# A change to a kernel

A Trainium2 kernel in Tile. Each change is traced through the code before it is run; then its result is given, and at the end why.

## The reference

~~~python
import jax, jax.numpy as jnp
from jax import lax
import numpy as np
D_MODEL = 1024
BATCH = 1
SEQ = 1024
DEPTH = 1
POOL_WINDOWS = (2, 4, 8, 16)
POOL_WIDTH = D_MODEL // 2
POOL_GROUP = POOL_WIDTH // len(POOL_WINDOWS)
N_HEADS = 8
QK_NOPE = 64
QK_ROPE = 32
QK_HEAD = QK_NOPE + QK_ROPE
V_HEAD = 64
ATTN_WIDTH = N_HEADS * V_HEAD
Q_LORA = D_MODEL // 4
KV_LORA = D_MODEL // 8
MIX_WIDTH = POOL_WIDTH + ATTN_WIDTH
IN_SPLITS = (POOL_WIDTH, POOL_WIDTH, Q_LORA, KV_LORA, QK_ROPE, ATTN_WIDTH)
IN_WIDTH = sum(IN_SPLITS)
ROPE_THETA = 10000.0
Q_BLOCK = 128
EPS = 1e-6
kernel_name = "hybrid_pool_mla_adaln_encoder_layer"
def rmsnorm(x, g):
    xf = x.astype(jnp.float32)
    r = lax.rsqrt(jnp.mean(xf * xf, axis=-1, keepdims=True) + EPS)
    return (xf * r).astype(x.dtype) * g
def rope_tables(positions):
    inv = ROPE_THETA ** (-jnp.arange(0, QK_ROPE, 2, dtype=jnp.float32) / QK_ROPE)
    ang = positions.astype(jnp.float32)[..., None] * inv
    return jnp.cos(ang)[:, :, None, :], jnp.sin(ang)[:, :, None, :]
def apply_rope(x, cos, sin):
    x1, x2 = jnp.split(x, 2, axis=-1)
    cos = cos.astype(x.dtype)
    sin = sin.astype(x.dtype)
    return jnp.concatenate([x1 * cos - x2 * sin, x2 * cos + x1 * sin], axis=-1)
def multiscale_pool(u, pool_w, pool_scale):
    B, S, P = u.shape
    uf = u.astype(jnp.float32)
    cs = jnp.concatenate([jnp.zeros((B, 1, P), jnp.float32), jnp.cumsum(uf, axis=1)], axis=1)
    t = jnp.arange(S)
    outs = []
    for gi, w in enumerate(POOL_WINDOWS):
        lo = jnp.clip(t - w // 2, 0, S)
        hi = jnp.clip(t + (w - w // 2), 0, S)
        csg = cs[..., gi * POOL_GROUP:(gi + 1) * POOL_GROUP]
        cnt = (hi - lo).astype(jnp.float32)[None, :, None]
        mean = (jnp.take(csg, hi, axis=1) - jnp.take(csg, lo, axis=1)) / cnt
        diff = (mean - uf[..., gi * POOL_GROUP:(gi + 1) * POOL_GROUP]).astype(u.dtype)
        outs.append(jnp.einsum('bsc,cd->bsd', diff, pool_w[gi]))
    return jnp.concatenate(outs, axis=-1) * pool_scale
def latent_attention(q_lat, kv_lat, k_rope_raw, cos, sin, g_q_lat, w_uq, g_kv_lat, w_ukv, g_qnorm, g_knorm):
    B, S, _ = q_lat.shape
    q = jnp.einsum('bsr,rd->bsd', rmsnorm(q_lat, g_q_lat), w_uq).reshape(B, S, N_HEADS, QK_HEAD)
    kv = jnp.einsum('bsr,rd->bsd', rmsnorm(kv_lat, g_kv_lat), w_ukv).reshape(B, S, N_HEADS, QK_NOPE + V_HEAD)
    k_nope, v = kv[..., :QK_NOPE], kv[..., QK_NOPE:]
    k_rope = jnp.broadcast_to(k_rope_raw[:, :, None, :], (B, S, N_HEADS, QK_ROPE))
    k = jnp.concatenate([k_nope, k_rope], axis=-1)
    q = rmsnorm(q, g_qnorm)
    k = rmsnorm(k, g_knorm)
    q = jnp.concatenate([q[..., :QK_NOPE], apply_rope(q[..., QK_NOPE:], cos, sin)], axis=-1)
    k = jnp.concatenate([k[..., :QK_NOPE], apply_rope(k[..., QK_NOPE:], cos, sin)], axis=-1)
    scale = QK_HEAD ** -0.5
    nblk = S // Q_BLOCK
    qb = q.reshape(B, nblk, Q_BLOCK, N_HEADS, QK_HEAD).transpose(1, 0, 2, 3, 4)
    def attend(qblk):
        s = jnp.einsum('bqhd,bkhd->bhqk', qblk, k, preferred_element_type=jnp.float32) * scale
        p = jax.nn.softmax(s, axis=-1)
        return jnp.einsum('bhqk,bkhd->bqhd', p.astype(v.dtype), v)
    o = lax.map(attend, qb)
    return o.transpose(1, 0, 2, 3, 4).reshape(B, S, ATTN_WIDTH)
def setup_inputs(seed: int = 0) -> dict:
    key = jax.random.key(seed)
    ks = jax.random.split(key, 20)
    L, D = DEPTH, D_MODEL
    nrm = lambda k, shape, fan: jax.random.normal(k, shape, jnp.float32) * fan ** -0.5
    gain = lambda k, shape: 1.0 + 0.05 * jax.random.normal(k, shape, jnp.float32)
    return {
        "x": jax.random.normal(ks[0], (BATCH, SEQ, D), jnp.float32),
        "c": jax.random.normal(ks[1], (BATCH, D), jnp.float32),
        "positions": jnp.tile(jnp.arange(SEQ, dtype=jnp.int32)[None, :], (BATCH, 1)),
        "ada_w": nrm(ks[2], (L, D, 3 * D), D) * 0.5,
        "ada_b": 0.02 * jax.random.normal(ks[3], (L, 3 * D), jnp.float32),
        "norm_g": gain(ks[4], (L, D)),
        "w_in": nrm(ks[5], (L, D, IN_WIDTH), D),
        "pool_w": nrm(ks[6], (L, len(POOL_WINDOWS), POOL_GROUP, POOL_GROUP), POOL_GROUP),
        "pool_scale": gain(ks[7], (L, POOL_WIDTH)),
        "g_q_lat": gain(ks[8], (L, Q_LORA)),
        "w_uq": nrm(ks[9], (L, Q_LORA, N_HEADS * QK_HEAD), Q_LORA),
        "g_kv_lat": gain(ks[10], (L, KV_LORA)),
        "w_ukv": nrm(ks[11], (L, KV_LORA, N_HEADS * (QK_NOPE + V_HEAD)), KV_LORA),
        "g_qnorm": gain(ks[12], (L, QK_HEAD)),
        "g_knorm": gain(ks[13], (L, QK_HEAD)),
        "w_out": nrm(ks[14], (L, MIX_WIDTH, D), MIX_WIDTH),
    }
def reference(x, c, positions, ada_w, ada_b, norm_g, w_in, pool_w, pool_scale, g_q_lat, w_uq,
              g_kv_lat, w_ukv, g_qnorm, g_knorm, w_out):
    cos, sin = rope_tables(positions)
    offs = list(np.cumsum(IN_SPLITS)[:-1])
    h = x
    c_act = jax.nn.silu(c)
    for l in range(DEPTH):
        mod = jnp.einsum('bd,de->be', c_act, ada_w[l]) + ada_b[l]
        shift, scale, gate = jnp.split(mod, 3, axis=-1)
        xn = rmsnorm(h, norm_g[l]) * (1.0 + scale[:, None, :]) + shift[:, None, :]
        proj = jnp.einsum('bsd,de->bse', xn, w_in[l])
        u_pool, g_pool, q_lat, kv_lat, k_rope_raw, g_attn = jnp.split(proj, offs, axis=-1)
        y_pool = multiscale_pool(u_pool, pool_w[l], pool_scale[l]) * jax.nn.silu(g_pool)
        y_attn = latent_attention(q_lat, kv_lat, k_rope_raw, cos, sin, g_q_lat[l], w_uq[l],
                                  g_kv_lat[l], w_ukv[l], g_qnorm[l], g_knorm[l]) * jax.nn.silu(g_attn)
        y = jnp.einsum('bsm,md->bsd', jnp.concatenate([y_pool, y_attn], axis=-1), w_out[l])
        h = h + gate[:, None, :] * y
    return h
_drawn_inputs = setup_inputs
def setup_inputs(seed=0):
    import zlib
    import numpy as np
    out = dict(_drawn_inputs(seed))
    spreads = {}
    factors = {'ada_b': 5.407,
     'norm_g': 5.913,
     'pool_scale': 8.0,
     'g_q_lat': 8.0,
     'w_uq': 4.902,
     'g_kv_lat': 8.0,
     'g_qnorm': 8.0,
     'g_knorm': 8.0}
    for name, (base, spread) in spreads.items():
        noise = np.random.default_rng([zlib.crc32(name.encode()), seed]).standard_normal(out[name].shape)
        drawn = base * np.exp(spread * noise) if base else spread * noise
        out[name] = __import__('jax').numpy.asarray(drawn.astype(out[name].dtype))
    for name, factor in factors.items():
        out[name] = (out[name] * factor).astype(out[name].dtype)
    return out
~~~

## The kernel

This version passes the check below. Parts that the changes do not touch are left out, as marked.

~~~python
from contextlib import ExitStack
import concourse.bass as bass
import concourse.tile as tile
from concourse import mybir
from concourse._compat import with_exitstack
from concourse.masks import make_identity
F32 = mybir.dt.float32
F32R = mybir.dt.float32r
F16 = mybir.dt.float16
I32 = mybir.dt.int32
AF = mybir.ActivationFunctionType
ALU = mybir.AluOpType
AX = mybir.AxisListType
PSUM = bass.MemoryType.PSUM
P = 128
S = 1024
D = 1024
NK = 8
H = 8
LAT = 416
HD = 96
HW = 97
VW = 130
EPS = 1e-6
WINDOWS = (2, 4, 8, 16)
MAGIC = 12582912.0
TWO_PI_PARTS = (6.28125, 0.001934051513671875, 1.255422830581665e-06, 2.430839973754928e-10)
INV_2PI = 0.15915494309189535
GC = 384
XH = 6
XS = (0, 1)
YX = (1, 2)
SMK = 0
SQ = 512
TBK = 4
YS = (8, 9, 10, 11, 12, 13)
NF = 6
LAG = 6
RR = (2,)
RSP = (1, 2, 3, 4)
RSL = ()
YT = (4, 5)
AF0 = (1,)
AFL = (2, 6)
ON = 2
GTG = ("xl5", "xh6", "xl6", "xh7")
RT = ("xh4", "xl4", "xh5", "xh1")
LN2 = 0.6931471805599453
SM_AB, SM_NG, SM_GL, SM_PS, SM_INV, SM_EDGE, SM_N = 0, 24, 32, 35, 39, 55, 119
@with_exitstack
def body(ctx, tc, small, cond, xT, ada_sc, ada_sh, ada_gt, w_lat, w_fm, pool_w, w_uq, w_ukv, gains, pos, w_out, out):
    nc = tc.nc
    V, A, G, T, SY = nc.vector, nc.scalar, nc.gpsimd, nc.tensor, nc.sync
    def f32(ap):
        return ap.bitcast(F32)
    cp = ctx.enter_context(tc.tile_pool(name="const", bufs=1))
    wp = ctx.enter_context(tc.tile_pool(name="wring", bufs=2))
    xp = ctx.enter_context(tc.tile_pool(name="xsplit", bufs=1))
    def const(shape, name, dt=F32):
        return cp.tile(shape, dt, tag=name, name=name)
    sm = const([P, SM_N], "small")
    adab_s = sm[:, SM_AB:SM_AB + 24]
    ng_s = sm[:, SM_NG:SM_NG + 8]
    glat_s = sm[:, SM_GL:SM_GL + 3]
    ps_s = sm[:, SM_PS:SM_PS + 4]
    inv_s = sm[:, SM_INV:SM_INV + 16]
    edge_s = sm[:, SM_EDGE:SM_EDGE + 64]
    ident = const([P, P], "ident")
    make_identity(nc, ident)
    identr = const([P, P], "identr", F32R)
    V.tensor_copy(identr, ident)
    ones = const([P, P], "ones")
    V.memset(ones, 1.0)
    ebias = const([P, 1], "ebias")
    V.memset(ebias, 6.0 * LN2)
    ab1 = const([P, NK], "ab1")
    a_col = const([P, NK], "a_col")
    shift = const([P, NK], "shift")
    gate = const([P, NK], "gate")
    rstd = const([P, NK], "rstd")
    rb = const([P, S], "rb")
    bias_fm = const([P, 12], "bias_fm")
    vsc = const([P, 1], "vsc")
    ksc = const([P, 1], "ksc")
    esc = const([P, 1], "esc")
    nesc = const([P, 1], "nesc")
    xh = [xp.tile([P, S], F32R, tag=f"xh{k}", name=f"xh{k}") for k in range(NK)]
    xl = [xp.tile([P, S], F32R, tag=f"xl{k}", name=f"xl{k}") for k in range(NK)]
    def mod_col(dst, w, cb):
        V.scalar_tensor_tensor(w, w, 1.0, cb, ALU.mult, ALU.mult, accum_out=dst)
    def rsqrt0(y, v):
        V.tensor_scalar(y.bitcast(I32), v.bitcast(I32), 1, None, ALU.logical_shift_right)
        V.tensor_scalar(y.bitcast(I32), y.bitcast(I32), -1.0, 1597463007.0, ALU.mult, ALU.add)
    def rsqrt_(tmp, dst, ssq, n, d):
        v, t = tmp[:, 0, :n], tmp[:, 1, :n]
        V.tensor_scalar(v, ssq, 1.0 / d, EPS, ALU.mult, ALU.add)
        rsqrt0(dst, v)
        for _ in range(3):
            V.tensor_tensor(t, dst, dst, ALU.mult)
            V.scalar_tensor_tensor(t, t, -0.5, v, ALU.mult, ALU.mult)
            V.scalar_tensor_tensor(dst, t, 1.5, dst, ALU.add, ALU.mult)
    pre = ctx.enter_context(ExitStack())
    bank = pre.enter_context(tc.tile_pool(name="psB", bufs=7, space=PSUM))
    smallp = pre.enter_context(tc.tile_pool(name="psC", bufs=1, space=PSUM))
    def bk(name):
        return bank.tile([P, 512], F32, tag="b", name=name)
    def sbk(name):
        return smallp.tile([P, 512], F32, tag="sm", name=name)
    fm_ps = {}
    def fm_weights(i):
        raw = wp.tile([P, NK, P], F32, tag="raw", name=f"fraw{i}")
        SY.dma_start(raw, w_fm[i])
        hi = wp.tile([P, NK, P], F32R, tag="whi", name=f"whi{i}")
        lo = wp.tile([P, NK, P], F32R, tag="wlo", name=f"wlo{i}")
        for k in range(NK):
            ak = a_col[:, k:k + 1]
            A.activation(hi[:, k, :], raw[:, k, :], AF.Copy, scale=ak)
            V.scalar_tensor_tensor(lo[:, k, :], raw[:, k, :], ak, f32(hi[:, k, :]), ALU.mult, ALU.subtract)
        return raw, hi, lo
    def fm_bias(i, pb):
        G.tensor_tensor(pb, pb, shift.unsqueeze(2).broadcast_to([P, NK, P]), ALU.mult)
        for n in (4, 2, 1):
            G.tensor_tensor(pb[:, :n], pb[:, :n], pb[:, n:2 * n], ALU.add)
        psb = sbk(f"psb{i}")
        T.matmul(psb[:, 0:1], pb[:, 0, :], ones[:, 0:1], start=True, stop=True)
        V.tensor_copy(bias_fm[:, i:i + 1], psb[:, 0:1])
    def fm_mm(i, hi, lo, k0=0, k1=NK):
        if k0 == 0:
            fm_ps[i] = [bk(f"fps{i}_{n}") for n in range(2)]
        ps = fm_ps[i]
        for k in range(k0, k1):
            for j, (w, x_) in enumerate(((hi, xh), (hi, xl), (lo, xh))):
                for n in range(2):
                    T.matmul(ps[n], w[:, k, :], x_[k][:, n * 512:(n + 1) * 512],
                             start=(k == 0 and j == 0), stop=(k == NK - 1 and j == 2))
        return ps
    fm_w = {}
    def fm_tile(i):
        if i not in fm_w:
            fm_w[i] = fm_weights(i)
        raw, hi, lo = fm_w.pop(i)
        if i + 1 < 12:
            fm_w[i + 1] = fm_weights(i + 1)
        ps = fm_mm(i, hi, lo)
        fm_bias(i, raw)
        return ps
    tab = ctx.enter_context(ExitStack())
    tb = tab.enter_context(tc.tile_pool(name="tab", bufs=1, side="right"))
    TA = tb.tile([P, NK, 32], F32, tag="TA", name="TA")
    TB = tb.tile([P, NK, 32], F32, tag="TB", name="TB")
    krr = tb.tile([P, NK, 32], F32, tag="krr", name="krr")
    rqk = tb.tile([P, 2, NK, H], F32, tag="rqk", name="rqk")
    up = ctx.enter_context(ExitStack())
    mp = up.enter_context(tc.tile_pool(name="mid", bufs=1, side="right"))
    lat = mp.tile([P, NK, LAT], F32, tag="lat", name="lat")
    rlat = mp.tile([P, 2, NK], F32, tag="rlat", name="rlat")
    gn = rb[:, 704:896].rearrange("p (i c) -> p i c", i=2)
    ggk = mp.tile([P, 64], F32, tag="ggk", name="ggk")
    gqr, gkr = gn[:, 0, 64:], gn[:, 1, 64:]
    KA = krr
    KB = mp.tile([P, NK, 32], F32, tag="KB", name="KB")
    pos_i = mp.tile([P, NK], I32, tag="pos_i", name="pos_i")
    posf = mp.tile([P, NK], F32, tag="posf", name="posf")
    wu_tags = ("wuqh", "wuql", "wkvh", "wkvl")
    with ExitStack() as pa:
        ap = pa.enter_context(tc.tile_pool(name="pA", bufs=1))
        cb = ap.tile([P, D], F32, tag="cb", name="cb")
# ... lines 168 to 170 left out
        wlh = [ap.tile([P, LAT], F32R, tag=f"wlh{k}", name=f"wlh{k}") for k in range(NK)]
        wll = [ap.tile([P, LAT], F32R, tag=f"wll{k}", name=f"wll{k}") for k in range(NK)]
        wlr = [ap.tile([P, LAT], F32, tag=f"wlr{k}", name=f"wlr{k}") for k in range(NK)]
        sumsq = ap.tile([P, S], F32, tag="sumsq", name="sumsq")
        a_raw = ap.tile([P, NK], F32, tag="a_raw", name="a_raw")
        sh_raw = ap.tile([P, NK], F32, tag="sh_raw", name="sh_raw")
        NT1 = 7
        lps = [bk(f"lps{t}") for t in range(NT1)]
        def lat_mm(ps, t, k, passes=(0, 1, 2)):
            ts_ = slice(t * P, (t + 1) * P)
            for i in passes:
                l, r = ((xh, wlh), (xh, wll), (xl, wlh))[i]
                T.matmul(ps[:, :LAT], l[k][:, ts_], r[k], start=(k == 0 and i == 0),
                         stop=(k == NK - 1 and i == 2))
        ascs = []
        for k in range(NK):
            pool, tag = (wp, "raw") if k in (0, 1, 6, 7) else (mp, wu_tags[k - 2])
            ascs.append(pool.tile([P, D], F32, tag=tag, name=f"asc{k}"))
        def lat_prep(k):
            xr = ap.tile([P, S], F32, tag="xr", name=f"xr{k}", bufs=3)
# ... lines 191 to 197 left out
            V.tensor_scalar(a_col[:, k:k + 1], a_raw[:, k:k + 1], ab1[:, k:k + 1], ng_s[:, k:k + 1],
                            ALU.add, ALU.mult)
            A.activation(xh[k], xr, AF.Copy)
            G.tensor_tensor(xl[k], xr, f32(xh[k]), ALU.subtract)
            A.activation(wlh[k], wlr[k], AF.Copy, scale=a_col[:, k:k + 1])
            V.scalar_tensor_tensor(wll[k], wlr[k], a_col[:, k:k + 1], f32(wlh[k]), ALU.mult, ALU.subtract)
            return xr
        def lat_sq(k, xr):
            if k == 0:
                A.activation(sumsq, xr, AF.Square)
            else:
                sq = ap.tile([P, S], F32, tag="sq", name=f"sq{k}", bufs=2)
                A.activation(sq, xr, AF.Square)
                for eng, c_ in ((V, slice(0, SQ)), (G, slice(SQ, S))):
                    eng.tensor_tensor(sumsq[:, c_], sumsq[:, c_], sq[:, c_], ALU.add)
        def small_loads():
            SY.dma_start(gn, gains)
            SY.dma_start(pos_i, pos)
        def tables():
            V.tensor_tensor(ggk, gn[:, 0, 0:64], gn[:, 1, 0:64], ALU.mult)
            gm = rb[:, 512:704].rearrange("p (i c) -> p i c", i=3)
            p2 = ap.tile([P, 4], F32, tag="p2", name="p2")
# ... lines 220 to 248 left out
            for ta, tb_, g in ((TA, TB, gqr), (KA, KB, gkr)):
                for hf in range(2):
                    c_ = slice(hf * 16, hf * 16 + 16)
                    gb = g[:, c_].unsqueeze(1).broadcast_to([P, NK, 16])
                    V.tensor_tensor(ta[:, :, c_], cs, gb, ALU.mult)
                    V.tensor_tensor(tb_[:, :, c_], sn, gb, ALU.mult)
        xrs = {0: lat_prep(0)}
        for k in range(NK):
# ... lines 257 to 266 left out
        for t in range(NT1):
            A.activation(lat[:, t, :], lps[t][:, :LAT], AF.Copy)
        fraw0, fhi0, flo0 = fm_weights(0)
        pst = sbk("pst")
        for t in range(NK):
            T.matmul(pst[:, t:t + 1], sumsq[:, t * P:(t + 1) * P], ones[:, 0:1], start=True, stop=True)
        rsqrt_(ap.tile([P, 2, NK], F32, tag="rx", name="rx"), rstd, pst[:, :NK], NK, D)
        lp7 = bk("lps7")
        for k in range(NK):
            lat_mm(lp7, 7, k)
        A.activation(lat[:, 7, :], lp7[:, :LAT], AF.Copy)
        for d in range(NK):
            if d < 4:
                ash = mp.tile([P, D], F32, tag=wu_tags[d], name=f"ash{d}")
            elif d < 7:
                ash = ap.tile([P, D], F32, tag="xr", name=f"ash{d}", bufs=3)
            else:
                ash = ap.tile([P, D], F32, tag="sq", name=f"ash{d}", bufs=2)
# ... lines 285 to 289 left out
        for t in range(NK):
            dg = ap.tile([P, P], F32, tag="dg", name=f"dg{t}", bufs=3)
            V.tensor_scalar(dg, ident, rstd[:, t:t + 1], None, ALU.mult)
            if t % 4 == 0:
                pr = bk(f"pr{t}")
            T.matmul(pr[:, (t % 4) * P:(t % 4 + 1) * P], ones, dg, start=True, stop=True)
            if t % 4 == 3:
                A.activation(rb[:, (t - 3) * P:(t + 1) * P], pr, AF.Copy)
        fm_mm(0, fhi0, flo0, 5, 8)
        fm_w[1] = fm_weights(1)
        lacc = ap.tile([P, LAT], F32, tag="lacc", name="lacc")
        for k in range(NK):
            if k == 0:
                V.tensor_scalar(lacc, wlr[k], shift[:, 0:1], None, ALU.mult)
            else:
                V.scalar_tensor_tensor(lacc, wlr[k], shift[:, k:k + 1], lacc, ALU.mult, ALU.add)
        pbl = sbk("pbl")
        T.matmul(pbl[:, :LAT], ones, lacc, start=True, stop=True)
        lbias = lacc
        A.activation(lbias, pbl[:, :LAT], AF.Copy)
        lssq = const([P, 2, NK], "lssq")
        for t in range(NK):
            V.scalar_tensor_tensor(lat[:, t, :], lat[:, t, :], rstd[:, t:t + 1], lbias, ALU.mult, ALU.add)
            for j, (c0, c1) in enumerate(((0, 256), (256, 384))):
                jk = ap.tile([P, 256], F32, tag="ljk", name=f"ljk{t}{j}", bufs=2)
                A.activation(jk[:, :c1 - c0], lat[:, t, c0:c1], AF.Square, accum_out=lssq[:, j, t:t + 1])
        wuqh = mp.tile([P, 2, 768], F32R, tag="wuqh", name="wuqh")
        wuql = mp.tile([P, 2, 768], F32R, tag="wuql", name="wuql")
        wkvh = mp.tile([P, 1024], F32R, tag="wkvh", name="wkvh")
        wkvl = mp.tile([P, 1024], F32R, tag="wkvl", name="wkvl")
        for k in range(2):
            uqr = ap.tile([P, 768], F32, tag="xr", name=f"uqr{k}", bufs=3)
            SY.dma_start(uqr, w_uq[:, k, :])
            A.activation(wuqh[:, k, :], uqr, AF.Copy, scale=glat_s[:, k:k + 1])
            V.scalar_tensor_tensor(wuql[:, k, :], uqr, glat_s[:, k:k + 1], f32(wuqh[:, k, :]),
                                   ALU.mult, ALU.subtract)
        ukr = ap.tile([P, 1024], F32, tag="xr", name="ukr", bufs=3)
        SY.dma_start(ukr, w_ukv)
        A.activation(wkvh, ukr, AF.Copy, scale=glat_s[:, 2:3])
        V.scalar_tensor_tensor(wkvl, ukr, glat_s[:, 2:3], f32(wkvh), ALU.mult, ALU.subtract)
        rsqrt_(cp.tile([P, 2, NK], F32, tag="rq", name="rq"), rlat[:, 0, :], lssq[:, 0, :], NK, 256)
        rsqrt_(cp.tile([P, 2, NK], F32, tag="rk", name="rk"), rlat[:, 1, :], lssq[:, 1, :], NK, 128)
        sqv = ap.tile([P, 512], F32, tag="sq", name="sqv", bufs=2)
        A.activation(sqv, ukr[:, 512:], AF.Square, scale=glat_s[:, 2:3])
        pv = sbk("pv")
        T.matmul(pv, ones, sqv, start=True, stop=True)
        vmx = const([P, 1], "vmx")
        V.tensor_reduce(vmx, pv, AX.X, ALU.max)
        V.tensor_scalar(vmx, vmx, float(P), 1e-30, ALU.mult, ALU.max)
        vbits = const([P, 1], "vbits")
# ... lines 340 to 343 left out
    qp = ctx.enter_context(tc.tile_pool(name="qkv", bufs=1, reuse_waits="tile"))
    QT = qp.tile([P, NK, H, HD], F32, tag="QT", name="QT")
    KT = qp.tile([P, NK, H, HD], F32, tag="KT", name="KT")
    VT = qp.tile([P, NK, H, VW], F16, tag="VT", name="VT")
    G.memset(VT[:, :, :, 64:65], 1.0)
    yp = [qp.tile([P, S], F32, tag="yp0", name="yp0")]
    upl = up.enter_context(tc.tile_pool(name="pU", bufs=1, side="right"))
    ssq = upl.tile([P, 2, NK, H], F32, tag="ssq", name="ssq")
    kr2 = upl.tile([P, NK], F32, tag="kr2", name="kr2")
    rkv = upl.tile([P, NK], F32, tag="rkv", name="rkv")
    V.tensor_scalar(rkv, rlat[:, 1, :], vsc, None, ALU.mult)
    def rope_key():
        V.tensor_tensor(KA, lat[:, :, 384:416], KA, ALU.mult)
        V.tensor_tensor(KB, lat[:, :, 384:416], KB, ALU.mult)
        V.tensor_tensor(krr[:, :, 0:16], KA[:, :, 0:16], KB[:, :, 16:32], ALU.subtract)
        V.tensor_tensor(krr[:, :, 16:32], KA[:, :, 16:32], KB[:, :, 0:16], ALU.add)
    def rb_mul(dst, ps):
        for n in range(2):
            V.tensor_tensor(dst[:, n * 512:(n + 1) * 512], ps[n], rb[:, n * 512:(n + 1) * 512], ALU.mult)
    def up_tr(t):
        pt = sbk(f"pt{t}")
        for j in range(3):
            T.transpose(pt[:, j * P:(j + 1) * P], lat[:, t, j * P:(j + 1) * P], ident)
        lth = upl.tile([P, 3, P], F32R, tag="lth", name=f"lth{t}", bufs=2)
        ltl = upl.tile([P, 3, P], F32R, tag="ltl", name=f"ltl{t}", bufs=2)
        p3 = pt[:, :384].rearrange("p (j c) -> p j c", j=3)
        A.activation(lth, p3, AF.Copy)
        V.tensor_tensor(ltl, p3, f32(lth), ALU.subtract)
        return lth, ltl
    def up_tok(t, lth, ltl):
        rq = rlat[:, 0, t:t + 1]
        rk = rlat[:, 1, t:t + 1]
        for n in range(2):
# ... lines 377 to 382 left out
            pqv = pq[:, :384].rearrange("p (h d) -> p h d", h=4)
            A.activation(QT[:, t, n * 4:n * 4 + 4, :], pqv, AF.Copy, scale=rq)
            A.activation(pqv, pqv, AF.Square, scale=rq)
            V.tensor_reduce(ssq[:, 0, t, n * 4:n * 4 + 4], pqv, AX.X, ALU.add)
# ... lines 387 to 394 left out
        A.activation(pkv[0], pkv[0], AF.Square, scale=rk)
        V.tensor_reduce(ssq[:, 1, t, :], pkv[0], AX.X, ALU.add)
        A.activation(VT[:, t, :, 0:64], pkv[1], AF.Copy, scale=rkv[:, t:t + 1])
        V.scalar_tensor_tensor(VT[:, t, :, 65:129], pkv[1], rkv[:, t:t + 1], VT[:, t, :, 0:64],
                               ALU.mult, ALU.subtract)
        jk = upl.tile([P, 32], F32, tag="jk", name=f"jk{t}", bufs=2)
        A.activation(jk, lat[:, t, 384:416], AF.Square, accum_out=kr2[:, t:t + 1])
    def up_norm():
        V.tensor_tensor(ssq[:, 1], ssq[:, 1], kr2.unsqueeze(2).broadcast_to([P, NK, H]), ALU.add)
        tmp = upl.tile([P, 2, P], F32, tag="lth", name="rh", bufs=2)
        rsqrt_(tmp, rqk.rearrange("p a t h -> p (a t h)"), ssq.rearrange("p a t h -> p (a t h)"), 2 * NK * H, 96)
        V.tensor_scalar(rqk[:, 0], rqk[:, 0], 128.0 * HD ** -0.5, None, ALU.mult)
        V.tensor_scalar(rqk[:, 1], rqk[:, 1], ksc, None, ALU.mult)
# ... lines 408 to 413 left out
    for t in range(NK):
        if t == 2:
            fm_w[2] = fm_weights(2)
        nxt = up_tr(t + 1) if t + 1 < NK else None
        up_tok(t, *lt)
        lt = nxt
    A.activation(yp[0], yp[0], AF.Silu, bias=bias_fm[:, 0:1])
# ... lines 421 to 423 left out
    gp = ctx.enter_context(tc.tile_pool(name="gates", bufs=1, reuse_waits="tile"))
    yp += [gp.tile([P, S], F32, tag=f"yp{i}", name=f"yp{i}") for i in range(1, 4)]
    dpx = ctx.enter_context(ExitStack())
    dp = dpx.enter_context(tc.tile_pool(name="pD", bufs=1, side="right", reuse_waits="tile"))
    def pool_sums(gi, ps):
        w = WINDOWS[gi]
        u = dp.tile([P, S + 16], F32, tag="t0", name=f"u{gi}")
# ... lines 431 to 434 left out
        A.activation(uc, uc, AF.Identity, bias=bias_fm[:, 2 * gi + 1:2 * gi + 2])
        s_ = gp.tile([P, S + 16], F32, tag="gT0", name=f"s{gi}_0")
        G.tensor_tensor(s_[:, 1:S + 15], u[:, 0:S + 14], u[:, 1:S + 15], ALU.add)
        lo_, m = 1, 1
        for lev in range(gi):
            n_ = gp.tile([P, S + 16], F32, tag=f"gT{1 - lev % 2}", name=f"s{gi}_{lev + 1}")
            l2, h2 = lo_ + m, S + 16 - lo_ - m
            G.tensor_tensor(n_[:, l2:h2], s_[:, l2 - m:h2 - m], s_[:, l2 + m:h2 + m], ALU.add)
            s_, lo_, m = n_, l2, m * 2
        hw = w // 2
        V.tensor_tensor(s_[:, 8:8 + hw], s_[:, 8:8 + hw], edge_s[:, gi * 16:gi * 16 + hw], ALU.mult)
# ... lines 446 to 449 left out
        dh = gp.tile([P, S], F32R, tag="gT2", name=f"dh{gi}")
        dl = gp.tile([P, S], F32R, tag="gT3", name=f"dl{gi}")
        A.activation(dh, sc, AF.Copy)
        V.tensor_tensor(dl, sc, f32(dh), ALU.subtract)
        return dh, dl
    def pool_map(gi, dh, dl):
        pwr = dp.tile([P, P], F32, tag="pwr", name=f"pwr{gi}")
        SY.dma_start(pwr, pool_w[gi])
        pwh = dp.tile([P, P], F32R, tag="pwh", name=f"pwh{gi}")
        pwl = dp.tile([P, P], F32R, tag="pwl", name=f"pwl{gi}")
# ... lines 460 to 462 left out
        for n in range(2):
            c_ = slice(n * 512, (n + 1) * 512)
            pp = bk(f"pps{gi}{n}")
            for j, (w_, d_) in enumerate(((pwh, dh), (pwh, dl), (pwl, dh))):
                T.matmul(pp, w_, d_[:, c_], start=(j == 0), stop=(j == 2))
            V.scalar_tensor_tensor(sg[:, c_], pp, ps_s[:, gi:gi + 1], sg[:, c_], ALU.mult, ALU.mult)
    def up_tail(t):
        V.tensor_tensor(QT[:, t], QT[:, t], rqk[:, 0, t, :].unsqueeze(2).broadcast_to([P, H, HD]), ALU.mult)
        V.tensor_tensor(KT[:, t, :, 0:64], KT[:, t, :, 0:64],
                        rqk[:, 1, t, :].unsqueeze(2).broadcast_to([P, H, 64]), ALU.mult)
        V.tensor_tensor(KT[:, t, :, 64:], krr[:, t, :].unsqueeze(1).broadcast_to([P, H, 32]),
                        rqk[:, 1, t, :].unsqueeze(2).broadcast_to([P, H, 32]), ALU.mult)
        ra = dp.tile([P, H, 32], F32, tag="ra", name=f"ra{t}")
        rbt = dp.tile([P, H, 32], F32, tag="rbt", name=f"rbt{t}")
        V.tensor_tensor(ra, QT[:, t, :, 64:], TA[:, t, :].unsqueeze(1).broadcast_to([P, H, 32]), ALU.mult)
        V.tensor_tensor(rbt, QT[:, t, :, 64:], TB[:, t, :].unsqueeze(1).broadcast_to([P, H, 32]), ALU.mult)
        V.tensor_tensor(QT[:, t, :, 64:80], ra[:, :, 0:16], rbt[:, :, 16:32], ALU.subtract)
        V.tensor_tensor(QT[:, t, :, 80:96], ra[:, :, 16:32], rbt[:, :, 0:16], ALU.add)
    pend = None
    for gi in range(4):
        if gi == 0:
            up_tail(0)
        else:
            rb_mul(yp[gi], fm_tile(2 * gi))
            A.activation(yp[gi], yp[gi], AF.Silu, bias=bias_fm[:, 2 * gi:2 * gi + 1])
        ps = fm_tile(2 * gi + 1) if gi else fm_ps[1]
        if pend is not None:
            pool_map(*pend)
        pend = (gi, *pool_sums(gi, ps))
# ... lines 492 to 494 left out
    up_tail(7)
    gT = [None] * 4
    def gate_tile(i, ps):
        gT[i] = gp.tile([P, S], F32, tag=f"gT{i}", name=f"gT{i}")
        rb_mul(gT[i], ps)
        A.activation(gT[i], gT[i], AF.Silu, bias=bias_fm[:, 8 + i:9 + i])
    gate_tile(0, fm_tile(8))
    ps = fm_tile(9)
# ... lines 503 to 507 left out
    dp = dpx.enter_context(tc.tile_pool(name="pD2", bufs=1, side="right", reuse_waits="tile"))
    ep = ctx.enter_context(tc.tile_pool(name="pE", bufs=2, reuse_waits="tile"))
    qs, ks = {}, {}
    srcs = {}
    def src_init(b, tiles):
        srcs[b] = tiles
        for w in range(2):
            V.memset(tiles[w][:, :, :, 0:1], 0.0)
            V.memset(tiles[w][:, :, :, HW:], 0.0)
        V.memset(tiles[1][:, 0, :, 0:1], 1.0)
    def conv_hi(h, w, t0=0, t1=NK):
        V.tensor_copy(srcs[h % 2][w][:, 0, t0:t1, 1:HW], (QT, KT)[w][:, t0:t1, h, :])
    def conv_lo(h, w, eng, t0=0, t1=NK):
        s_ = srcs[h % 2][w]
        eng.tensor_tensor(s_[:, 1, t0:t1, 1:HW], (QT, KT)[w][:, t0:t1, h, :], s_[:, 0, t0:t1, 1:HW], ALU.subtract)
    def turn(h, w):
        if w == 0 and h > 1:
            G.memset(srcs[h % 2][0][:, 0, 0:4, 0:1], 0.0)
        if h == 0:
            d_ = (dp.tile([P, 2, S], F16, tag="t2", name="q0") if w == 0 else
                  dp.tile([P, 2, S], F16, tag="t3", name="k0"))
        else:
            d_ = xp.tile([P, 2, S], F16, tag=f"x{'hl'[w]}{h % 3}", name=f"{'qk'[w]}{h}")
        SY.dma_start_transpose(d_.rearrange("p a (t c) -> p (a t) c", c=P),
                               srcs[h % 2][w].rearrange("p a t c -> p (a t c)"))
        (qs, ks)[w][h] = (d_[:, 0], d_[:, 1])
    mx0 = ep.tile([P, 4, 2], F32, tag="mx", name="mx0")
    def first_max(qt, n):
        ps = bk(f"rs0{qt}{n}")
        T.matmul(ps, qs[0][0][:HW, qt * P:(qt + 1) * P], ks[0][0][:HW, n * 512:(n + 1) * 512],
                 start=True, stop=True)
        V.tensor_reduce(mx0[:, qt, n:n + 1], ps, AX.X, ALU.max)
    def prep_max(h, qt):
        ps = rsp.tile([P, 2, 512], F32, tag="r", name=f"rs{h}{qt}")
        for n in range(2):
            T.matmul(ps[:, n], qs[h][0][:HW, qt * P:(qt + 1) * P], ks[h][0][:HW, n * 512:(n + 1) * 512],
                     start=True, stop=True)
        s_ = srcs[h % 2][0]
        V.tensor_reduce(s_[:, 0, qt, 0:1], ps, AX.XY, ALU.max, negate=True)
        if qt == 3:
            SY.dma_start_transpose(qs[h][0][:, 0:512].rearrange("p (t c) -> p t c", c=P),
                                   s_[:, 0, 0:4, :].rearrange("p t c -> p (t c)"))
    def first_row():
        nm = ep.tile([P, 4], F32R, tag="nm", name="nm0")
        V.tensor_reduce(nm, mx0, AX.X, ALU.max, negate=True)
        ps = bk("row0")
        for i in range(4):
            T.matmul(ps[0:1, i * P:(i + 1) * P], nm[:, i:i + 1], identr, start=True, stop=True)
        A.activation(qs[0][0][0:1, 0:512], ps[0:1, :], AF.Copy)
    src_init(0, [dp.tile([P, 2, NK, P], F16, tag=f"t{w}", name=f"src0{w}") for w in range(2)])
    for w in (1, 0):
        conv_hi(0, w)
        conv_lo(0, w, V)
        turn(0, w)
    gate_tile(2, fm_tile(10))
    raw, hi, lo = fm_w.pop(11)
    for j in range(8):
# ... lines 565 to 568 left out
        if j == 4:
            src_init(1, [xp.tile([P, 2, NK, P], F16, tag=f"x{a}3", name=f"src1{a}") for a in "hl"])
            for w in (1, 0):
                conv_hi(1, w)
                conv_lo(1, w, G)
                turn(1, w)
        if j == 6:
            first_row()
    fm_bias(11, raw)
    gT[3] = gp.tile([P, S], F32, tag="gT3", name="gT3")
    rb_mul(gT[3], ps)
    pre.close()
    ctx.enter_context(tc.manual_schedule())
    stp = ctx.enter_context(tc.tile_pool(name="psS", bufs=2, space=PSUM, reuse_waits="tile"))
    avp = ctx.enter_context(tc.tile_pool(name="psV", bufs=1, space=PSUM, reuse_waits="tile"))
    rsp = ctx.enter_context(tc.tile_pool(name="psR", bufs=1, space=PSUM, reuse_waits="tile"))
    jobs = [(h, st_ // 4, st_ % 4) for h in range(H) for st_ in range(8)]
    stt, pfs, pas, pts, bps = {}, {}, {}, {}, {}
    rings = {"a": [0, (xp, "xl5"), (xp, "xh6"), (xp, "xl6"), (xp, "xh7"), (wp, "whi")],
             "t": [0, (wp, "wlo"), (wp, "wlo"), (dp, "t2"), (dp, "t3")]}
    def a_tile(r, shape, name):
        ring = rings[r]
        pool, tag = ring[1 + ring[0] % (len(ring) - 1)]
        ring[0] += 1
        return pool.tile(shape, F16, tag=tag, name=name)
    def scores(i, n):
        h, hf, j = jobs[i]
        if n == 0:
            pool, tag = (rsp, "r") if hf and j in RR else (stp, "st")
            stt[i] = pool.tile([P, 2, 512], F32, tag=tag, name=f"st{h}{hf}{j}")
        qh_, ql_ = qs[h]
        kh_, kl_ = ks[h]
        if hf == 0:
            kt = j * 2 + n
            for a, (l, r) in enumerate(((kh_, qh_), (kh_, ql_), (kl_, qh_))):
                T.matmul(stt[i][:, n], l[:HW, kt * P:(kt + 1) * P], r[:HW, 0:512], start=(a == 0), stop=(a == 2))
            return
        qt = 4 + j
        for a, (l, r) in enumerate(((qh_, kh_), (qh_, kl_), (ql_, kh_))):
            T.matmul(stt[i][:, n], l[:HW, qt * P:(qt + 1) * P], r[:HW, n * 512:(n + 1) * 512],
                     start=(a == 0), stop=(a == 2))
        if n:
            bps[i] = ep.tile([P, 1], F32, tag="bp", name=f"bp{h}{j}")
            V.tensor_reduce(bps[i], stt[i], AX.XY, ALU.max)
            V.tensor_scalar(bps[i], bps[i], nesc, 6.0 * LN2, ALU.mult, ALU.add)
    def expo(i):
        h, hf, j = jobs[i]
        pfs[i] = xp.tile([P, 2, 512], F32, tag=("xh4", "xl4", "xh5")[i % 3], name=f"p{h}{hf}{j}")
        A.activation(pfs[i], stt.pop(i), AF.Exp, bias=bps.pop(i) if hf else ebias, scale=esc)
    def p_hi(i):
        h, hf, j = jobs[i]
        pas[i] = a_tile("a", [P, 2, 2, 512], f"ph{h}{hf}{j}")
        A.activation(pas[i][:, 0], pfs[i], AF.Copy)
    def p_lo(i, eng, c_):
        eng.tensor_tensor(pas[i][:, 1, :, c_], pfs[i][:, :, c_], pas[i][:, 0, :, c_], ALU.subtract)
    def p_turn(i):
        h, hf, j = jobs[i]
        if hf:
            pts[i] = a_tile("t", [P, 2 * NK, P], f"pt{h}{j}")
            SY.dma_start_transpose(pts[i], pas.pop(i).rearrange("p a n c -> p (a n c)"))
    avt = {}
    opair = {}
    def attend(i, n):
        h, hf, j = jobs[i]
        if j == 0 and n == 0:
            avt[0] = avp.tile([P, 2, 512], F32, tag="av", name=f"av{h}{hf}")
        def acc(qt, kt, hi, lo):
            o_ = avt[0][:, qt // 2, (qt % 2) * 256:(qt % 2) * 256 + 129]
            T.matmul(o_, hi, VT[:, kt, h, 0:129], start=kt == 0 and qt % 2 == 0, stop=False, skip_group_check=True)
            T.matmul(o_[:, 0:65], lo, VT[:, kt, h, 0:65], start=False, stop=kt == NK - 1, skip_group_check=True)
        if hf == 0:
            for qt in range(4):
                c_ = slice(qt * P, (qt + 1) * P)
                acc(qt, j * 2 + n, pas[i][:, 0, n, c_], pas[i][:, 1, n, c_])
            if n:
                pas.pop(i)
        else:
            for kt in range(4 * n, 4 * n + 4):
                acc(j, kt, pts[i][:, kt], pts[i][:, NK + kt])
    ovs = {}
    def out_copy(i):
        h, hf, _ = jobs[i]
        a4 = avt[0].rearrange("p b (i c) -> p (b i) c", i=2)
        ov = ovs[h, hf] = rb[:, hf * 512:hf * 512 + 260].rearrange("p (i c) -> p i c", i=4)
        A.activation(ov, a4[:, :, 64:129], AF.Copy)
        V.tensor_tensor(ov[:, :, 1:], a4[:, :, 0:64], ov[:, :, 1:], ALU.add)
    def out_norm(i):
        h, hf, _ = jobs[i]
        ov = ovs.pop((h, hf))
        rec = ep.tile([P, 4, 1], F32, tag="rec", name=f"rec{h}{hf}")
        V.tensor_scalar(rec, ov[:, :, 0:1], vsc, None, ALU.mult)
        V.reciprocal(rec, rec)
        if h % 2 == 0 and hf == 0:
            opair[0] = xp.tile([P, 2, 4, P], F32, tag="xl7", name=f"op{h}")
        V.tensor_tensor(opair[0][:, hf, :, (h % 2) * 64:(h % 2) * 64 + 64], ov[:, :, 1:],
                        rec.broadcast_to([P, 4, 64]), ALU.mult)
    last = []
    def out_tr(i, pt=None):
        h, hf, _ = jobs[i]
        pt = rsp.tile([P, 2, 512], F32, tag="r", name=f"yt{h}{hf}")[:, 0] if pt is None else pt
        for j in range(4):
            T.transpose(pt[:, j * P:(j + 1) * P], opair[0][:, hf, j, :], ident)
        c_ = slice(hf * 512, hf * 512 + 512)
        if h < H - 1:
            V.tensor_tensor(gT[h // 2][:, c_], pt, gT[h // 2][:, c_], ALU.mult)
        else:
            if hf == 0:
                last.append(dp.tile([P, S], F32, tag="t0", name="ylast"))
            V.tensor_copy(last[0][:, c_], pt)
    yh, yl = [None] * NK, [None] * NK
    yq, yk = [], []
    def y_split(k, halves=(0, 1), parts=(0, 1)):
        if not yq:
            yq.append(qp.tile([P, 6, S], F32R, tag="QT", name="yq"))
            yk.append(qp.tile([P, 6, S], F32R, tag="KT", name="yk"))
        if 0 in halves and 0 in parts and k < 6:
            t_, j = (yq, yk)[k // 3][0], 2 * (k % 3)
            yh[k], yl[k] = t_[:, j], t_[:, j + 1]
        elif 0 in halves and 0 in parts:
            pool, th, tl = ((xp, "xh0", "xl0"), (dp, "t1", "t2"))[k - 6]
            yh[k] = pool.tile([P, S], F32R, tag=th, name=f"yh{k}")
            yl[k] = pool.tile([P, S], F32R, tag=tl, name=f"yl{k}")
        y = (yp + gT)[k]
        c_ = slice(halves[0] * 512, halves[-1] * 512 + 512)
        if 0 in parts:
            A.activation(yh[k][:, c_], y[:, c_], AF.Copy)
        if 1 in parts:
            V.tensor_tensor(yl[k][:, c_], y[:, c_], f32(yh[k][:, c_]), ALU.subtract)
    ow = {}
    def out_load(d):
        raw = wp.tile([P, NK, P], F32, tag="raw", name=f"oraw{d}")
        SY.dma_start(raw, w_out[d])
        ow[d] = [raw]
    def out_split(d, halves=(0, 1), parts=(0, 1), eng=V):
        if 0 in halves and 0 in parts:
            for m, tag in enumerate(("whi", "wlo")):
                ow[d].append(xp.tile([P, NK, P], F32R, tag=f"x{'hl'[m]}{d + 2}", name=f"o{tag}{d}") if d < 2 else
                             wp.tile([P, NK, P], F32R, tag=tag, name=f"o{tag}{d}"))
        raw, hi, lo = ow[d]
        c_ = slice(halves[0] * 4, halves[-1] * 4 + 4)
        if 0 in parts:
            A.activation(hi[:, c_], raw[:, c_], AF.Copy)
        if 1 in parts:
            eng.tensor_tensor(lo[:, c_], raw[:, c_], f32(hi[:, c_]), ALU.subtract)
    gc = {}
    def gate_cols(d):
        agt = xp.tile([P, D], F32, tag=GTG[d % 4], name=f"agt{d}")
        SY.dma_start(agt, ada_gt[d])
        gc[d] = agt
    extra = {}
    XE = G
    def at(h, step, f, *a):
        extra.setdefault((h, step), []).append((f, a))
    at(4, 0, out_load, 0)
    at(4, 0, out_load, 1)
    for n in range(2):
        for part in range(2):
            for d in range(2):
                at(XH + d, XS[part] + 4 * n, out_split, d, (n,), (part,), XE)
            at(6 + n, YX[part] + 4 - 4 * n, y_split, 0, (n,), (part,))
    xr, ps = {}, {}
    def res_load(d):
        xr[d] = xp.tile([P, S], F32, tag=RT[d % 4], name=f"xres{d}")
        SY.dma_start(xr[d], xT[d])
    def new(d):
        pool, tag = (stp, "st") if d % 3 else (rsp, "r")
        t_ = pool.tile([P, 2, 512], F32, tag=tag, name=f"ops{d}")
        ps[d] = [t_[:, 0], t_[:, 1]]
    def fill(d, k0, k1, ns=(0, 1)):
        hi, lo = ow[d][1:]
        for k in range(k0, k1):
            for j, (w_, y_) in enumerate(((hi, yh), (hi, yl), (lo, yh))):
                for n in ns:
                    T.matmul(ps[d][n], w_[:, k, :], y_[k][:, n * 512:(n + 1) * 512],
                             start=(k == 0 and j == 0), stop=(k == NK - 1 and j == 2))
    def out_end(d, n):
        c_ = slice(n * 512, n * 512 + 512)
        V.scalar_tensor_tensor(xr[d][:, c_], ps[d][n], gate[:, d:d + 1], xr[d][:, c_], ALU.mult, ALU.add)
        if d == NK - 1:
            SY.dma_start(out[d][:, c_], xr[d][:, c_])
        elif n:
            SY.dma_start(out[d], xr[d])
    at(7, 8, new, 0)
    for k in range(NF):
        at(7, 8 + k, fill, 0, k, k + 1)
    for k in range(1, 7):
        at(7, YS[k - 1], y_split, k)
    for i in range(len(jobs) + LAG + 1):
        live = i < len(jobs)
        h, step = i // 8, i % 8
        a_ = i - LAG
        av_ok = 0 <= a_ < len(jobs)
        rsu = RSP.index(step) if live and h + 1 < H and step in RSP else None
        e_ = i - 1 if 0 <= i - 1 < len(jobs) else None
        if 0 <= i - 3 < len(jobs):
            p_lo(i - 3, V, slice(GC, 512))
            pfs.pop(i - 3)
            p_turn(i - 3)
        if av_ok and step in AF0:
            attend(a_, 0)
        if live:
            scores(i, 0)
        if rsu is not None and step not in RSL:
            prep_max(h + 1, rsu)
        if live and h + 2 < H and step < 4:
            c_ = (1 - step // 2, step % 2 * 4, step % 2 * 4 + 4)
            conv_hi(h + 2, *c_)
            conv_lo(h + 2, c_[0], G, *c_[1:])
            if step % 2:
                turn(h + 2, c_[0])
        n_ = a_ - (ON if live else 1)
        if 0 <= n_ < len(jobs) and jobs[n_][2] == 3 and jobs[n_][:2] in ovs:
            out_norm(n_)
        if e_ is not None and jobs[e_][1] == 0:
            expo(e_)
        if 0 <= i - 2 < len(jobs):
            p_hi(i - 2)
            p_lo(i - 2, G, slice(0, GC))
        if e_ is not None and jobs[e_][1]:
            expo(e_)
        if av_ok and step not in AF0 + AFL:
            attend(a_, 0)
        if live:
            scores(i, 1)
        if av_ok and step in AFL:
            attend(a_, 0)
        if rsu is not None and step in RSL:
            prep_max(h + 1, rsu)
        y_ = next((a_ - YT[hf] for hf in (0, 1) if 0 <= a_ - YT[hf] < len(jobs) and
                   jobs[a_ - YT[hf]][1:] == (hf, 3) and jobs[a_ - YT[hf]][0] % 2), None)
        if y_ is not None:
            out_tr(y_, None if live else stp.tile([P, 2, 512], F32, tag="st", name="yt7")[:, 0])
        if av_ok:
            attend(a_, 1)
            if jobs[a_][2] == 3:
                out_copy(a_)
        for f, a in extra.pop((min(h, H - 1), i - 8 * min(h, H - 1)), []):
            f(*a)
    assert not extra
    fill(0, NF, 7)
    out_tr(len(jobs) - 1, avp.tile([P, 2, 512], F32, tag="av", name="ytl")[:, 0])
    A.activation(gT[3], gT[3], AF.Silu, bias=bias_fm[:, 11:12])
    cb2 = dp.tile([P, D], F32, tag="t3", name="cb2")
    SY.dma_start(cb2, cond)
    A.activation(cb2, cb2, AF.Silu)
    V.tensor_tensor(gT[3], last[0], gT[3], ALU.mult)
    y_split(7)
    for d in range(2):
        res_load(d)
    out_load(2)
    for d in range(4):
        gate_cols(d)
    new(1)
    fill(1, 0, 4)
    fill(0, 7, 8)
    for d in range(NK):
        mod_col(gate[:, d:d + 1], gc.pop(d), cb2)
        if d + 4 < NK:
            gate_cols(d + 4)
        if d == 3:
            out_split(2)
    V.tensor_tensor(gate, gate, adab_s[:, 16:24], ALU.add)
    fill(1, 4, 8)
    for d in range(2, NK):
        if d + 1 < NK:
            out_load(d + 1)
        res_load(d)
        new(d)
        if d == 2:
            fill(2, 0, 8)
            for n in range(2):
                out_end(0, n)
            out_split(3)
            for n in range(2):
                out_end(1, n)
                out_end(2, n)
            continue
        for ns in ((0,), (1,)) if d == NK - 1 else ((0, 1),):
            fill(d, 0, 8, ns)
        if d + 1 < NK:
            out_split(d + 1)
        for n in range(2):
            out_end(d, n)
_INV = [1.0, 0.5623413324356079, 0.3162277638912201, 0.17782793939113617, 0.10000000149011612,
        0.05623413249850273, 0.03162277489900589, 0.017782794311642647, 0.009999999776482582,
        0.005623413249850273, 0.003162277629598975, 0.0017782794311642647, 0.0010000000474974513,
        0.000562341301701963, 0.0003162277571391314, 0.00017782794020604342]
def _layout(x, c, positions, ada_w, ada_b, norm_g, w_in, pool_w, pool_scale, g_q_lat, w_uq,
            g_kv_lat, w_ukv, g_qnorm, g_knorm, w_out):
    import numpy as np
    def cols(v):
        return v.reshape(-1, P).T
# ... lines 861 to 892 left out
def kernel(**inputs):
# ... lines 894 to 900 left out
    for name, a in arrays.items():
        feed[f"in_{name}"] = a
        args.append(nc.dram_tensor(f"in_{name}", a.shape, mybir.dt.from_np(a.dtype), kind="ExternalInput").ap())
    args.append(nc.dram_tensor("out_0_dram", (NK, P, S), F32, kind="ExternalOutput").ap())
# ... lines 905 to 909 left out
~~~

## The check

Each version is built for the chip and then run in the instruction-level simulator with its race detector on. The run must end, and the outputs must be finite and agree with the reference within bounds. A version can fail by a data race, a semaphore race, a deadlock, NaN or inf, wrong values, a read of memory that it has not written, or a refusal by the build. The simulator fills memory that was never written with NaN and refuses most reads of bytes that still belong to an earlier tile. Tile gives a tile its slot at its first write; tiles of one tag take their slots in the order in which the code first writes them, while other ready work may be reordered; a deadlock over slots is found when the kernel is built. The race detector takes semaphore waits and drains, with what follows from them, as order. Queue order serves between TensorE's matmuls and transposes, except in the row-tile case below; on another engine it does not order a compute instruction's write after an earlier compute instruction's read, whatever the distance. It also counts as data races, when nothing orders them, two engines on one PSUM bank and 32-partition quadrant, reads included; two matmuls from different row tiles of one tiling mode into one bank and quadrant; and two Pool instructions in which different Q7 cores both read or both write the same 16 partitions, the cores being counted from each operand's start partition. A wait on an engine's compute instruction covers its earlier compute instructions. Most reads of SBUF or PSUM bytes last written under another tensor's name are refused, padding included.

## Change 1, to the kernel above

~~~diff
--- before.py
+++ after.py
@@ -38,11 +38,12 @@
 LAG = 6
 RR = (2,)
 RSP = (1, 2, 3, 4)
-RSL = ()
-YT = (4, 5)
-AF0 = (1,)
+RSL = (1, 2, 3, 4)
+AF0 = (1, 5)
 AFL = (2, 6)
-ON = 2
+ON = (2, 2)
+TS = (4, 6)
+VH = (4, 5, 6, 7)
 GTG = ("xl5", "xh6", "xl6", "xh7")
 RT = ("xh4", "xl4", "xh5", "xh1")
 LN2 = 0.6931471805599453
@@ -618,7 +619,8 @@
     def p_hi(i):
         h, hf, j = jobs[i]
         pas[i] = a_tile("a", [P, 2, 2, 512], f"ph{h}{hf}{j}")
-        A.activation(pas[i][:, 0], pfs[i], AF.Copy)
+        c_ = slice(0, GC if i % 8 in VH else 512)
+        A.activation(pas[i][:, 0, :, c_], pfs[i][:, :, c_], AF.Copy)
     def p_lo(i, eng, c_):
         eng.tensor_tensor(pas[i][:, 1, :, c_], pfs[i][:, :, c_], pas[i][:, 0, :, c_], ALU.subtract)
     def p_turn(i):
@@ -663,18 +665,18 @@
         V.tensor_tensor(opair[0][:, hf, :, (h % 2) * 64:(h % 2) * 64 + 64], ov[:, :, 1:],
                         rec.broadcast_to([P, 4, 64]), ALU.mult)
     last = []
-    def out_tr(i, pt=None):
-        h, hf, _ = jobs[i]
-        pt = rsp.tile([P, 2, 512], F32, tag="r", name=f"yt{h}{hf}")[:, 0] if pt is None else pt
-        for j in range(4):
-            T.transpose(pt[:, j * P:(j + 1) * P], opair[0][:, hf, j, :], ident)
-        c_ = slice(hf * 512, hf * 512 + 512)
+    def out_tr(h, hfs, pt):
+        for hf in hfs:
+            for j in range(4):
+                T.transpose(pt[:, hf, j * P:(j + 1) * P], opair[0][:, hf, j, :], ident)
+        c_ = slice(hfs[0] * 512, hfs[-1] * 512 + 512)
+        pv = pt[:, hfs[0]:hfs[-1] + 1].rearrange("p b c -> p (b c)")
         if h < H - 1:
-            V.tensor_tensor(gT[h // 2][:, c_], pt, gT[h // 2][:, c_], ALU.mult)
+            V.tensor_tensor(gT[h // 2][:, c_], pv, gT[h // 2][:, c_], ALU.mult)
         else:
-            if hf == 0:
+            if not last:
                 last.append(dp.tile([P, S], F32, tag="t0", name="ylast"))
-            V.tensor_copy(last[0][:, c_], pt)
+            V.tensor_copy(last[0][:, c_], pv)
     yh, yl = [None] * NK, [None] * NK
     yq, yk = [], []
     def y_split(k, halves=(0, 1), parts=(0, 1)):
@@ -761,11 +763,16 @@
         rsu = RSP.index(step) if live and h + 1 < H and step in RSP else None
         e_ = i - 1 if 0 <= i - 1 < len(jobs) else None
         if 0 <= i - 3 < len(jobs):
+            if (i - 3) % 8 in VH:
+                V.tensor_copy(pas[i - 3][:, 0, :, GC:], pfs[i - 3][:, :, GC:])
             p_lo(i - 3, V, slice(GC, 512))
             pfs.pop(i - 3)
             p_turn(i - 3)
         if av_ok and step in AF0:
             attend(a_, 0)
+            attend(a_, 1)
+            if jobs[a_][2] == 3:
+                out_copy(a_)
         if live:
             scores(i, 0)
         if rsu is not None and step not in RSL:
@@ -774,11 +781,12 @@
             c_ = (1 - step // 2, step % 2 * 4, step % 2 * 4 + 4)
             conv_hi(h + 2, *c_)
             conv_lo(h + 2, c_[0], G, *c_[1:])
-            if step % 2:
-                turn(h + 2, c_[0])
-        n_ = a_ - (ON if live else 1)
-        if 0 <= n_ < len(jobs) and jobs[n_][2] == 3 and jobs[n_][:2] in ovs:
-            out_norm(n_)
+        if live and h + 2 < H and step in TS:
+            turn(h + 2, 1 - TS.index(step))
+        for hf in range(2):
+            for n_ in (a_ - ON[hf],) if live else range(a_ - ON[hf], a_):
+                if 0 <= n_ < len(jobs) and jobs[n_][1:] == (hf, 3) and jobs[n_][:2] in ovs:
+                    out_norm(n_)
         if e_ is not None and jobs[e_][1] == 0:
             expo(e_)
         if 0 <= i - 2 < len(jobs):
@@ -794,19 +802,19 @@
             attend(a_, 0)
         if rsu is not None and step in RSL:
             prep_max(h + 1, rsu)
-        y_ = next((a_ - YT[hf] for hf in (0, 1) if 0 <= a_ - YT[hf] < len(jobs) and
-                   jobs[a_ - YT[hf]][1:] == (hf, 3) and jobs[a_ - YT[hf]][0] % 2), None)
-        if y_ is not None:
-            out_tr(y_, None if live else stp.tile([P, 2, 512], F32, tag="st", name="yt7")[:, 0])
-        if av_ok:
+        if av_ok and step not in AF0:
             attend(a_, 1)
             if jobs[a_][2] == 3:
                 out_copy(a_)
+        if live and step == 0 and h in (3, 5, 7):
+            out_tr(h - 2, (0, 1), rsp.tile([P, 2, 512], F32, tag="r", name=f"yt{h}"))
+        if i == 68:
+            out_tr(H - 1, (0,), stp.tile([P, 2, 512], F32, tag="st", name="yt8"))
         for f, a in extra.pop((min(h, H - 1), i - 8 * min(h, H - 1)), []):
             f(*a)
     assert not extra
     fill(0, NF, 7)
-    out_tr(len(jobs) - 1, avp.tile([P, 2, 512], F32, tag="av", name="ytl")[:, 0])
+    out_tr(H - 1, (1,), avp.tile([P, 2, 512], F32, tag="av", name="ytl"))
     A.activation(gT[3], gT[3], AF.Silu, bias=bias_fm[:, 11:12])
     cb2 = dp.tile([P, D], F32, tag="t3", name="cb2")
     SY.dma_start(cb2, cond)
~~~

### Trace

1. The hunks in order.
- Constants: `RSL` takes all four `RSP` steps, `AF0` gains 5, `ON` becomes a pair, `YT` goes, `TS` and `VH` come.
- `p_hi`: for jobs 4 to 7 of each head ACT writes only columns 0:384 of the hi plane of the "a" ring tile.
- `out_tr`: takes `(h, hfs, pt)`, fills one or both banks of `pt`, then runs one V op.
- Loop top: V writes columns 384:512 of the hi plane; at `AF0` steps both attend halves and `out_copy` move ahead of `scores`.
- `turn` moves to steps 4 and 6; `out_norm` iterates over hf.
- `out_tr` calls move to step 0 of heads 3, 5, 7 (tag "r"), to i = 68 ("st") and to after the loop ("av").

2. Names. The only printed use of `YT` was the removed `y_` block, and `ON` is now read only as `ON[hf]`. `AF0 + AFL` still joins tuples. The name checks close.

3. Does each attend half run once? At step 1, a_ % 8 is 3, and at step 5 it is 7; both halves run there. At steps 2 and 6 half 0 runs under `AFL` and half 1 under `step not in AF0`. At 0, 3, 4 and 7 both late blocks run. In the tail, i = 65 gives a_ = 59 and i = 69 gives a_ = 63; i = 70 gives 64, so `av_ok` is false. Each half is issued once.

4. Are the inputs of the early attends ready? For a_ = 7 at i = 13, `pts[7]` was filled by `p_turn(7)` at i = 10. For a_ = 3 at i = 9, `p_hi(3)` ran at i = 5 and the last `p_lo(3, V, ...)` at i = 6. Everything needed is earlier in program order, so the manual schedule forms no cycle here.

5. The accumulator "av" has one slot. The tile of hf 0 is copied out at step 1 and the next is first written at step 2, after `scores(i, 1)`; hf 1 is copied at step 5 and the next is written at step 6. The last copy is at i = 69, and `ytl` comes after the loop. Each copy is issued before the next first write.

6. `out_norm`. First trip: `out_copy(3)` at i = 9, then `a_ - 2 = 3` at i = 11. For hf 1, job 7 is copied at 13 and normalised at 15. The `rb` ranges are 0:260 and 512:772, rewritten eight iterations later. Tail: job 55 is normalised at i = 63 (live). i = 64 scans 56, 57; i = 66 scans 58, 59 and takes 59; i = 70 scans 62, 63 and takes 63. `ovs.pop` with `in ovs` prevents a repeat. None is missed.

7. Is `opair` complete when transposed, and not yet replaced? Heads 0 and 1 are finished by `out_norm(15)` at i = 23, `out_tr(1, ...)` runs at i = 24, and the next `xl7` tile is made by job 19 at i = 27. The middle pair: 39, 40, 43. The third: 55, 56, 59. For heads 6 and 7, hf 0 finishes at 66 and is read at 68; hf 1 finishes at 70 and is read after the loop. All 128 columns are written before each read.

8. PSUM "r", one slot. Job 22 takes it at i = 22 and its `expo` reads it at i = 23, before `yt3` at i = 24; the V multiply reads that tile in the same trip, and `prep_max` follows at 25. `prep_max` now follows `scores(i, 1)` at steps 1 to 4, while the job in "r" is at step 6. Job 62 is read by `expo` at 63, and `new(0)` takes the slot at 64 with no other "r" user before `new(3)`. "st" at 68 follows job 63, whose `expo` is at 64. No first write precedes an older tile's last read.

9. `out_tr` shapes. `pt[:, 0:2]` becomes [128, 1024] against `gT[h // 2][:, 0:1024]`; for `(1,)` it is `pt[:, 1]`, [128, 512] against columns 512:1024. Each transpose output is 128 fp32 inside one bank. V reads one PSUM input and one SBUF input, inside the Trainium skill's limit of one PSUM tensor input for VectorE. `last` is created on hf 0 at 68, and hf 1 fills the rest before the `gT[3]` multiply. The y inputs gT[0], gT[1], gT[2] are finished at 24, 40, 56, while their splits run at i = 67, 68, 69.

10. Does the later `turn` break the queries? Head 2: conversions at i = 0 to 3, keys turned at 4, queries at 6, and `prep_max(2, 0)` at i = 9. The memset of column 0 at step 6 hits `srcs[0]`, whereas `prep_max(h + 1)` of steps 1 to 4 writes the other parity. The next head of that parity converts queries at steps 2 and 3 of i = 16 on, after `prep_max(2, 3)` issued its transpose at i = 12. Head 7 is turned at 44 and 46; its max row is sent at i = 52, before scores at 56 and before `out_split(1)` takes xh3 in head 7. From head 1 on the destination tags cycle h % 3: at step 4 of head h, for h from 2 on, the previous tenant, head h - 1, has had all its scores issued. All transposes stay on `SY`, so there is one transposing stream.

11. Split hi plane. Job 4: `expo` at i = 5, ACT writes [128, 2, 384] at 6, G subtracts 0:384 at 6. At i = 7 V writes [128, 2, 128] of hi and then subtracts the same 384:512. `pfs.pop` and `p_turn(4)` follow, so the transposed tile holds both planes in full. The tests agree: `i % 8 in VH` on the job, `(i - 3) % 8 in VH` in the loop. hf 0 jobs keep the full copy. The F32 to F16 V copy is SBUF to SBUF and legal, and the remainder is taken against the very hi written.

12. Could the new V copy hit an older tenant? It reads only `pfs[i]`, so unlike G's `p_lo` it does not follow ACT's first write through data. The ring has five entries: job 13 takes the place of job 8, whose last attend is issued at i = 14; the V copy of job 13 is issued at 16. Job 12 follows job 7, whose `p_turn` was issued at 10. So program order has the old readers first, and the wait must come from Tile's reuse tracking, which covers accessors of a tile and orders all semaphores itself. No printed line bypasses it; this is the residual risk.

13. `pfs` slots: job 4's is last read at i = 7 and its successor, job 7, is written by `expo` at i = 8. The added V copy sits before that, so three tags still suffice.

14. Weighing. The index, slot and ordering checks above close without a fault. The riskiest access is `V.tensor_copy(pas[i - 3][:, 0, :, GC:], ...)` into a recycled ring slot; it closes by its place before `p_lo` and `p_turn`, together with Tile's own reuse waits. The left-out parts are not decisive for these lines. The forecast is that the version passes.

Verdict before the run: it passes the check (chance of passing: 84 in 100).

### Result

The version passed the check.

## Why change 1 passed

A near version gave wrong values:

~~~text
output 0 (1, 1024, 1024): relative error 1.382e-01 (under 2e-2 is asked for); farthest at (0, 296, 504): -122.81674194335938 for -30.734458923339844
~~~

From that version to this one:

~~~diff
--- before.py
+++ after.py
@@ -807,6 +807,6 @@
             if jobs[a_][2] == 3:
                 out_copy(a_)
-        if live and step == 0 and h in (2, 4, 6):
-            out_tr(h - 1, (0, 1), rsp.tile([P, 2, 512], F32, tag="r", name=f"yt{h}"))
+        if live and step == 0 and h in (3, 5, 7):
+            out_tr(h - 2, (0, 1), rsp.tile([P, 2, 512], F32, tag="r", name=f"yt{h}"))
         if i == 68:
             out_tr(H - 1, (0,), stp.tile([P, 2, 512], F32, tag="st", name="yt8"))
~~~

The place that could most easily have broken is the `out_tr` call at step 0, because `opair[0]` is complete only after four `out_norm` calls. Heads 0 and 1 finish with `out_norm(15)`: job 15 is attended at i = 21 (`LAG = 6`) and normalised at i = 23 (`ON = (2, 2)`). `if live and step == 0 and h in (3, 5, 7):` with `h - 2` transposes that pair at i = 24, and the next `xl7` tile starts at i = 27.

The near version ran `out_tr(h - 1, ...)` at i = 16, 32 and 48. At i = 16 only jobs 3 and 7 had been normalised (i = 11 and 15); job 11 waits until i = 19. Columns 64:128 therefore held older bytes of the `xl7` slot: the x remainder for the first pair and, for the next two, likely the previous pair's odd head. Heads 1, 3 and 5 were wrong, while heads 6 and 7 kept their own calls. That fits a finite relative error of 1.382e-01; the message names no instruction. The check's text says most reads of stale bytes are refused, yet wrong values were reported; why no refusal came is not shown.

The rule is one of program order: Tile's tracking orders a read after the writes traced before it, and cannot supply a later one.

The trace in hindsight. Step 7 decided it: `out_norm(15)` at i = 23, `out_tr(1, ...)` at 24, next `xl7` tile at 27; 39, 40, 43 and 55, 56, 59 recount the same. Step 12's open doubt, the V copy into a recycled "a" slot, is settled for this build by the simulator pass only; the chip was not run. Step 12 leaned on Tile's tracking of slot reuse, a general property, not on a printed wait.

To carry over. When a call that reads a tile filled by several delayed steps is moved in a software-pipelined loop, compute the iteration of the last filling write of the part it reads and of the slot's next tenant, and check that the read falls between them.
